# A change to a kernel

A Trainium2 kernel in Tile. Each change is traced through the code before it is run; then its result is given, and at the end why.

## The inputs

From the reference program:

~~~python
D_MODEL = 2048
BATCH = 1
SEQ = 256
DEPTH = 2
GRID_W = 64
N_MIXERS = 2
HEAD_DIM = 128
A_HEADS = 16
A_KV_HEADS = 4
ROPE_THETA = 10000.0
A_Q_BLOCK = 128
A_QKV_WIDTH = (A_HEADS + 2 * A_KV_HEADS) * HEAD_DIM
B_GROUPS = ((128, 1), (512, 4), (2048, 16))
B_HEADS_PER_GROUP = 8
B_Q_BLOCK = 64
B_WIDTH = len(B_GROUPS) * B_HEADS_PER_GROUP * HEAD_DIM
B_QKV_WIDTH = 3 * B_WIDTH
REL_BUCKETS = 32
REL_MAX_DISTANCE = 1024
D_FF = 5632
CONV_WIDTH = 3
EPS = 1e-6
NEG_INF = -1e30
N_A_LAYERS = (DEPTH + 1) // 2
N_B_LAYERS = DEPTH // 2
kernel_name = "hybrid_axial_gqa_dilated_convffn_encoder"
_drawn_inputs = setup_inputs
def setup_inputs(seed: int = 0) -> dict:
    key = jax.random.key(seed)
    ks = jax.random.split(key, 16)
    f32 = jnp.float32
    nrm = lambda k, shape, sc: jax.random.normal(k, shape, f32) * sc
    return {
        "x": jax.random.normal(ks[0], (BATCH, SEQ, D_MODEL), f32),
        "a_w_qkv": nrm(ks[1], (N_A_LAYERS, D_MODEL, A_QKV_WIDTH), D_MODEL ** -0.5),
        "a_w_o": nrm(ks[2], (N_A_LAYERS, A_HEADS * HEAD_DIM, D_MODEL), (A_HEADS * HEAD_DIM) ** -0.5),
        "a_q_gain": 1.0 + nrm(ks[3], (N_A_LAYERS, HEAD_DIM), 0.02),
        "a_k_gain": 1.0 + nrm(ks[4], (N_A_LAYERS, HEAD_DIM), 0.02),
        "b_w_qkv": nrm(ks[5], (N_B_LAYERS, D_MODEL, B_QKV_WIDTH), D_MODEL ** -0.5),
        "b_w_o": nrm(ks[6], (N_B_LAYERS, B_WIDTH, D_MODEL), B_WIDTH ** -0.5),
        "rel_bias": nrm(ks[7], (REL_BUCKETS, len(B_GROUPS) * B_HEADS_PER_GROUP), 0.5),
        "mix_norm": 1.0 + nrm(ks[8], (DEPTH, D_MODEL), 0.02),
        "ffn_norm": 1.0 + nrm(ks[9], (DEPTH, D_MODEL), 0.02),
        "w_up": nrm(ks[10], (DEPTH, D_MODEL, 2 * D_FF), D_MODEL ** -0.5),
        "conv_w": nrm(ks[11], (DEPTH, CONV_WIDTH, 2 * D_FF), CONV_WIDTH ** -0.5),
        "conv_b": nrm(ks[12], (DEPTH, 2 * D_FF), 0.01),
        "w_down": nrm(ks[13], (DEPTH, D_FF, D_MODEL), D_FF ** -0.5),
        "final_norm": 1.0 + nrm(ks[14], (D_MODEL,), 0.02),
    }
def setup_inputs(seed=0):
    import zlib
    import numpy as np
    out = dict(_drawn_inputs(seed))
    spreads = {}
    factors = {'a_q_gain': 8.0,
     'a_k_gain': 8.0,
     'mix_norm': 8.0,
     'conv_b': 5.507,
     'final_norm': 21.625,
     'ffn_norm': 4.929,
     'rel_bias': 3.565}
    for name, (base, spread) in spreads.items():
        noise = np.random.default_rng([zlib.crc32(name.encode()), seed]).standard_normal(out[name].shape)
        drawn = base * np.exp(spread * noise) if base else spread * noise
        out[name] = __import__('jax').numpy.asarray(drawn.astype(out[name].dtype))
    for name, factor in factors.items():
        out[name] = (out[name] * factor).astype(out[name].dtype)
    return out
~~~

## The kernel

This version passes the check below.

~~~python
from contextlib import ExitStack
import concourse.bass as bass
import concourse.tile as tile
from concourse import mybir
from concourse._compat import with_exitstack
F32 = mybir.dt.float32
F32R = mybir.dt.float32r
AF = mybir.ActivationFunctionType
ALU = mybir.AluOpType
AX = mybir.AxisListType
P = 128
D = 2048
NT = 256
NKT = D // P
EPS = 1e-6
NPAIR = 11
HALVES = ((0, 6), (6, 11))
SCALE = 128.0 ** -0.5
NRAW, NHL = 3, 3
AHEAD = 30
NWARM = 11
@with_exitstack
def tile_encoder(ctx: ExitStack, tc: tile.TileContext, x, xT, w_a, w_ao, q_gain, k_gain, w_b, w_bo,
                 rel_bias, gains, w_up, conv, w_down, final_norm, rope, ident_c, onehot, out):
    nc = tc.nc
    PS = bass.MemoryType.PSUM
    cpool = ctx.enter_context(tc.tile_pool(name="cpool", bufs=1))
    hpool = ctx.enter_context(tc.tile_pool(name="hpool", bufs=1))
    spool = ctx.enter_context(tc.tile_pool(name="spool", bufs=1))
    small = ctx.enter_context(tc.tile_pool(name="small", bufs=2))
    accp = ctx.enter_context(tc.tile_pool(name="accp", bufs=4, space=PS))
    psp = ctx.enter_context(tc.tile_pool(name="psp", bufs=4, space=PS))
    dpool = ctx.enter_context(tc.tile_pool(name="dpool", bufs=1, space=bass.MemoryType.DRAM))
    ident = cpool.tile([P, P], F32, name="ident")
    gain = cpool.tile([P, 4, NKT], F32, name="gain")
    nc.scalar.dma_start(gain, gains)
    nc.gpsimd.dma_start(ident, ident_c)
    h = hpool.tile([P, 2, D], F32, name="h")
    nhalf = cpool.tile([P, 8], F32, name="nhalf")
    nc.gpsimd.memset(nhalf, -0.5)
    uid = [0]
    def nm(s):
        uid[0] += 1
        return f"{s}_{uid[0]}"
    def ps_tile():
        return psp.tile([P, 512], F32, tag="ps", name=nm("ps"))
    turn = [0]
    def copy(o, i):
        turn[0] ^= 1
        if turn[0]:
            nc.scalar.activation(o, i, AF.Copy)
        else:
            nc.vector.tensor_copy(o, i)
    pending = []
    def start(gen):
        if next(gen, StopIteration) is not StopIteration:
            pending.append(gen)
    def step():
        while pending:
            if next(pending[0], StopIteration) is not StopIteration:
                return
            pending.pop(0)
    def drain():
        while pending:
            step()
    def feed(accs, lhs, wap, first, last, by_m=False, pieces=1):
        raw = spool.tile([P, 4, 512], F32, tag="raw", name=nm("raw"), bufs=NRAW)
        rawf, w = raw.rearrange("p a c -> p (a c)"), 2048 // pieces
        for i in range(pieces):
            nc.sync.dma_start(rawf[:, i * w:(i + 1) * w], wap[:, i * w:(i + 1) * w])
        def mms(order):
            for m, kt in order:
                (wh, wl), j = hls[kt // 2], kt % 2
                xh, xl = lhs[kt]
                st, sp = first and kt == 0, last and kt == 3
                c = slice(m * P, (m + 1) * P)
                nc.tensor.matmul(accs[m], xh[:, c], wh[:, j, :], start=st, stop=False)
                nc.tensor.matmul(accs[m], xh[:, c], wl[:, j, :], start=False, stop=False)
                nc.tensor.matmul(accs[m], xl[:, c], wh[:, j, :], start=False, stop=sp)
        hls = []
        for s in range(2):
            wh = spool.tile([P, 2, 512], F32R, tag="wh", name=nm("wh"), bufs=NHL)
            wl = spool.tile([P, 2, 512], F32R, tag="wl", name=nm("wl"), bufs=NHL)
            r = raw[:, 2 * s:2 * s + 2, :]
            with tc.high_priority(offset=AHEAD):
                nc.scalar.activation(wh, r, AF.Copy)
                nc.vector.tensor_tensor(wl, r, wh.bitcast(F32), ALU.subtract)
            hls.append((wh, wl))
            if not by_m:
                mms([(m, kt) for kt in (2 * s, 2 * s + 1) for m in range(2)])
                step()
        if by_m:
            mms([(m, kt) for m in range(2) for kt in range(4)])
    def new_acc():
        return [accp.tile([P, 512], F32, tag="acc", name=nm("acc")) for _ in range(2)]
    def project(w, n, lhs, kgs, by_m=False):
        accs = new_acc()
        for i, kg in enumerate(kgs):
            end = i == len(kgs) - 1
            feed(accs, [lhs[4 * kg + j] for j in range(4)], w[n, kg], i == 0, end, by_m and end)
        return accs
    def project2(w, n0, n1, lhs, kgs, late, first_done, hook=None):
        a0, a1 = new_acc(), new_acc()
        early = len(kgs) - late
        for k, part in enumerate((range(early), range(early, len(kgs)))):
            if k == 1:
                drain()
            for accs, n in ((a0, n0), (a1, n1)):
                for i in part:
                    kg = kgs[i]
                    if hook is not None:
                        hook(n == n0, kg)
                    feed(accs, [lhs[4 * kg + j] for j in range(4)], w[n, kg], i == 0, i == len(kgs) - 1,
                         pieces=2 if hook is not None and i == 0 and n == n0 else 1)
                if k == 1 and n == n0:
                    first_done(a0)
        return a1
    def split(hi, lo, src):
        if lo is None:
            copy(hi, src)
            return
        nc.scalar.activation(hi, src, AF.Copy)
        nc.vector.tensor_tensor(lo, src, hi.bitcast(F32), ALU.subtract)
    def split_scaled(hi, lo, src, sc):
        nc.scalar.activation(hi, src, AF.Copy, scale=sc)
        if lo is None:
            return
        nc.vector.scalar_tensor_tensor(lo, src, sc, hi.bitcast(F32), ALU.mult, ALU.subtract)
    def mm3(o, lhsT, rhs, ls, rs, start, stop):
        (lh, ll), (rh, rl) = lhsT, rhs
        if ll is None:
            nc.tensor.matmul(o, lh[ls], rh[rs], start=start, stop=stop)
            return
        nc.tensor.matmul(o, lh[ls], rh[rs], start=start, stop=False)
        nc.tensor.matmul(o, lh[ls], rl[rs], start=False, stop=False)
        nc.tensor.matmul(o, ll[ls], rh[rs], start=False, stop=stop)
    def pair_tile(pool, shape, tag, bufs=1, whole=False):
        if whole:
            return pool.tile(shape, F32, tag=tag + "h", name=nm(tag), bufs=bufs), None
        return tuple(pool.tile(shape, F32R, tag=tag + c, name=nm(tag + c), bufs=bufs) for c in "hl")
    def new_slot(kt):
        return (hpool.tile([P, NT], F32R, tag=f"ah{kt}", name=nm("ah")),
                hpool.tile([P, NT], F32R, tag=f"al{kt}", name=nm("al")))
    def new_slots(kts):
        return {kt: new_slot(kt) for kt in kts}
    def sumsq_cols(ss, n, junk):
        for m in range(2):
            nc.scalar.activation(junk(), h[:, m, n * 512:(n + 1) * 512], AF.Square,
                                 accum_out=ss[:, m, n:n + 1])
    def transpose_cols(hT, n, g):
        for kp in range(2):
            if kp:
                yield
            t = ps_tile()
            for j in range(2):
                kt = 4 * n + 2 * kp + j
                for m in range(2):
                    nc.tensor.transpose(t[:, j * NT + m * P:j * NT + (m + 1) * P],
                                        h[:, m, kt * P:(kt + 1) * P], ident)
            for j in range(2):
                kt = 4 * n + 2 * kp + j
                hi = hpool.tile([P, NT], F32R, tag=f"xh{kt}", name=nm("xh"))
                lo = hpool.tile([P, NT], F32R, tag=f"xl{kt}", name=nm("xl"))
                split_scaled(hi, lo, t[:, j * NT:(j + 1) * NT], gain[:, g, kt:kt + 1])
                hT[kt] = (hi, lo)
    def late_transpose(hT, n, g):
        for _ in range(2):
            yield
        yield from transpose_cols(hT, n, g)
    def rsqrt_mean(dst, ss, n):
        w = ss.shape[-1]
        ms = small.tile([P, w], F32, tag="ms", name=nm("ms"))
        nc.vector.tensor_scalar(ms, ss, 1.0 / n, EPS, op0=ALU.mult, op1=ALU.add)
        nc.gpsimd.tensor_tensor(dst, ms, nhalf[:, :w], ALU.pow)
    warm = spool.tile([P, 2, 512], F32R, tag="wl", name="warm", bufs=NHL)
    nc.vector.memset(warm[:, 0, :].bitcast(F32), 0.0)
    wps = ps_tile()
    for _ in range(NWARM):
        nc.tensor.matmul(wps, warm[:, 0, :P], warm[:, 0, :], start=True, stop=True)
    def finish_rstd(ss):
        tot = small.tile([P, 2], F32, tag="tot", name=nm("tot"))
        nc.vector.tensor_reduce(tot, ss, axis=AX.X, op=ALU.add)
        rstd = small.tile([P, 2], F32, tag="rstd", name=nm("rstd"))
        rsqrt_mean(rstd, tot, D)
        return rstd
    def add_residual(accs, n):
        for m in range(2):
            hs = h[:, m, n * 512:(n + 1) * 512]
            nc.vector.tensor_tensor(hs, accs[m], hs, ALU.add)
    def new_ss():
        return small.tile([P, 2, 4], F32, tag="ss", name=nm("ss"))
    def junk_of(pool):
        return lambda: pool.tile([P, 512], F32, tag="junk", name=nm("junk"))
    def ffn(l, hT, ss_in, g_next, last, side=None):
        with tc.tile_pool(name=nm("fpool"), bufs=1) as fp:
            junk = junk_of(fp)
            cw = fp.tile([P, 4, 2 * NPAIR * 4], F32, name=nm("cw"))
            nc.gpsimd.dma_start(cw, conv[l])
            rstd = finish_rstd(ss_in)
            part = small.tile([P, 2], F32, tag="part", name=nm("part"), bufs=1)
            hTn, ss = {}, new_ss()
            if last:
                fin = fp.tile([P, D], F32, name="fin")
                nc.gpsimd.dma_start(fin, final_norm.partition_broadcast(P))
            def up_post(accs, blk, cv, after=None):
                us = []
                for m in range(2):
                    u = fp.tile([P, 512], F32, tag="us", name=nm("us"), bufs=4)
                    nc.scalar.activation(u, accs[m], AF.Copy, scale=rstd[:, m:m + 1])
                    us.append(u)
                yield
                for cp in range(2):
                    yield
                    t = ps_tile()
                    for j in range(2):
                        c = 2 * cp + j
                        for m in range(2):
                            nc.tensor.transpose(t[:, j * NT + m * P:j * NT + (m + 1) * P],
                                                us[m][:, c * P:(c + 1) * P], ident)
                    for j in range(2):
                        c = 2 * cp + j
                        ct = blk * 4 + c
                        s = t[:, j * NT:(j + 1) * NT]
                        o = cv[:, c, :]
                        nc.scalar.activation(o, s, AF.Identity, bias=cw[:, 3, ct:ct + 1],
                                             scale=cw[:, 1, ct:ct + 1])
                        for d0, d1, s0, tap in ((P, NT, 0, 0), (1, P, P, 0), (0, P, P, 2), (P, NT - 1, 1, 2)):
                            nc.vector.scalar_tensor_tensor(o[:, d0:d1], s[:, s0:s0 + d1 - d0],
                                                           cw[:, tap, ct:ct + 1], o[:, d0:d1],
                                                           ALU.mult, ALU.add)
                if after is not None:
                    yield
                    after()
            def glu(cg, cv, slots, k0):
                nc.scalar.activation(cg, cg, AF.Silu)
                nc.vector.tensor_tensor(cg, cg, cv, ALU.mult)
                for c in range(4):
                    hi, lo = slots[k0 + c]
                    split(hi, lo, cg[:, c, :])
            kgs = list(range(4))
            for hf, (p0, p1) in enumerate(HALVES):
                slots = {}
                for p in range(p0, p1):
                    slots.update(new_slots(range(4 * (p - p0), 4 * (p - p0) + 4)))
                    cg, cv = (fp.tile([P, 4, NT], F32, tag=t, name=nm(t), bufs=2) for t in ("cg", "cv"))
                    def after(cg=cg, cv=cv, slots=slots, k0=4 * (p - p0)):
                        glu(cg, cv, slots, k0)
                    if p == 0:
                        va = project2(w_up[l], p, NPAIR + p, hT, kgs, 1,
                                      lambda a, p=p, cg=cg: start(up_post(a, p, cg)))
                    else:
                        start(up_post(project(w_up[l], p, hT, kgs), p, cg))
                        va = project(w_up[l], NPAIR + p, hT, kgs)
                    start(up_post(va, NPAIR + p, cv, after))
                    if p == 1 and side is not None:
                        side()
                def done(accs, n):
                    if hf == 1 and last:
                        for m in range(2):
                            cols = slice(n * 512, (n + 1) * 512)
                            hs = h[:, m, cols]
                            nc.vector.tensor_tensor(hs, accs[m], hs, ALU.add)
                            if n < 3:
                                nc.scalar.activation(junk(), hs, AF.Square, accum_out=ss[:, m, n:n + 1])
                                nc.gpsimd.tensor_tensor(hs, hs, fin[:, cols], ALU.mult)
                            else:
                                nc.vector.scalar_tensor_tensor(junk(), hs, 1.0, hs, ALU.mult, ALU.mult,
                                                               accum_out=ss[:, m, n:n + 1])
                                finish(m)
                        if n == 2:
                            nc.vector.tensor_reduce(part, ss[:, :, :3], axis=AX.X, op=ALU.add)
                            nc.vector.tensor_scalar(part, part, 1.0 / D, EPS, op0=ALU.mult, op1=ALU.add)
                        return
                    add_residual(accs, n)
                    if hf == 1:
                        sumsq_cols(ss, n, junk)
                        start(late_transpose(hTn, n, g_next))
                def finish(m):
                    ms = small.tile([P, 1], F32, tag="ms", name=nm("ms"))
                    nc.vector.tensor_scalar(ms, ss[:, m, 3:4], 1.0 / D, part[:, m:m + 1],
                                            op0=ALU.mult, op1=ALU.add)
                    r = small.tile([P, 1], F32, tag="rstd", name=nm("rstd"))
                    nc.gpsimd.tensor_tensor(r, ms, nhalf[:, :1], ALU.pow)
                    for n in (3, 0, 1, 2):
                        hs = h[:, m, n * 512:(n + 1) * 512]
                        if n == 3:
                            nc.vector.scalar_tensor_tensor(hs, hs, r, fin[:, n * 512:(n + 1) * 512],
                                                           ALU.mult, ALU.mult)
                        elif n == 0 or m == 0:
                            nc.scalar.activation(hs, hs, AF.Copy, scale=r)
                        else:
                            nc.vector.tensor_scalar(hs, hs, r, None, op0=ALU.mult)
                        eng = nc.scalar if m == 1 and n % 2 == 0 else nc.sync
                        eng.dma_start(out.rearrange("(p m) c -> m p c", m=2)[m, :, n * 512:(n + 1) * 512], hs)
                np_ = p1 - p0
                wd = w_down[l][:, p0:p1]
                done(project2(wd, 0, 1, slots, list(range(np_)), 1, lambda a: done(a, 0)), 1)
                for n in (2, 3):
                    done(project(wd, n, slots, list(range(np_)), last and hf == 1 and n == 3), n)
        return hTn, ss
    def out_proj(w, slots, kgs, late, g_next, junk):
        hTn, ss = {}, new_ss()
        def done(accs, n):
            add_residual(accs, n)
            sumsq_cols(ss, n, junk)
            start(late_transpose(hTn, n, g_next))
        done(project2(w, 0, 1, slots, kgs, late, lambda a: done(a, 0)), 1)
        for n in (2, 3):
            done(project(w, n, slots, kgs), n)
        return hTn, ss
    def evac_scaled(pool, accs, rstd, bufs=2):
        o = pool.tile([P, 2, 512], F32, tag="stg", name=nm("stg"), bufs=bufs)
        for m in range(2):
            nc.scalar.activation(o[:, m, :], accs[m], AF.Copy, scale=rstd[:, m:m + 1])
        return o
    def evac_split(pool, accs, rstd, whole=False):
        hi, lo = pair_tile(pool, [P, 2, 512], "v", 1, whole)
        for m in range(2):
            split_scaled(hi[:, m, :], lo if lo is None else lo[:, m, :], accs[m], rstd[:, m:m + 1])
        return hi, lo
    def heads_T(o, s):
        for hp in range(2):
            if hp:
                yield
            t = ps_tile()
            for j in range(2):
                for m in range(2):
                    i = 2 * hp + j
                    nc.tensor.transpose(t[:, j * NT + m * P:j * NT + (m + 1) * P],
                                        s[:, m, i * P:(i + 1) * P], ident)
            hi, lo = (v if v is None else v[:, 2 * hp:2 * hp + 2, :].rearrange("p a c -> p (a c)") for v in o)
            split(hi, lo, t)
    def mixer_a():
        with tc.tile_pool(name="apool", bufs=1) as ap:
            junk = junk_of(ap)
            hT, ss_in = {}, new_ss()
            kgs = list(range(4))
            rp = ap.tile([P, 2, 2, P], F32, name="rp")
            gbs = [ap.tile([P, P], F32, name=f"gb{i}") for i in range(2)]
            tabs = {}
            rstd = []
            def tables():
                nc.sync.dma_start(rp, rope)
                for (nme, g), gb in zip((("k", k_gain), ("q", q_gain)), gbs):
                    nc.sync.dma_start(gb, g.partition_broadcast(P))
                    ct = ap.tile([P, 2, P], F32, name="ct_" + nme)
                    st = ap.tile([P, 2, P], F32, name="st_" + nme)
                    gv = gb.rearrange("p (f e c) -> p f e c", f=2, e=2)
                    for m in range(2):
                        nc.gpsimd.tensor_tensor(ct[:, m, :], rp[:, 0, m, :], gb, ALU.mult)
                        so = st[:, m, :].rearrange("p (f e c) -> p f e c", f=2, e=2)
                        si = rp[:, 1, m, :].rearrange("p (f e c) -> p f e c", f=2, e=2)
                        for e in range(2):
                            nc.gpsimd.tensor_tensor(so[:, :, e, :], si[:, :, e, :], gv[:, :, 1 - e, :], ALU.mult)
                    tabs[nme] = (ct, st)
            def load_xT(n):
                xt = ap.tile([P, 4, NT], F32, tag=("qTh", "qTl", "vh", "vl")[n], name=nm("xt"))
                nc.sync.dma_start(xt, xT[:, 4 * n:4 * n + 4, :])
                for j in range(4):
                    kt = 4 * n + j
                    hT[kt] = (hpool.tile([P, NT], F32R, tag=f"xh{kt}", name=nm("xh")),
                              hpool.tile([P, NT], F32R, tag=f"xl{kt}", name=nm("xl")))
                    split_scaled(*hT[kt], xt[:, j, :], gain[:, 0, kt:kt + 1])
            def load_x(n):
                nc.sync.dma_start(h[:, :, n * 512:(n + 1) * 512],
                                  x[:, n * 512:(n + 1) * 512].rearrange("(p m) c -> p m c", m=2))
                sumsq_cols(ss_in, n, junk)
            def hook(first_block, kg):
                if first_block and kg < 3:
                    load_xT(kg)
                elif first_block:
                    load_x(2)
                    load_x(3)
                    rstd.append(finish_rstd(ss_in))
                elif kg == 0:
                    load_xT(3)
                elif kg == 1:
                    load_x(0)
                    tables()
                elif kg == 2:
                    load_x(1)
            def qk_post(accs, which):
                s = evac_scaled(ap, accs, rstd[0], 1)
                ct, st = tabs[which]
                ssq = small.tile([P, 8], F32, tag="ssq", name=nm("ssq"))
                r = small.tile([P, 8], F32, tag="rqk", name=nm("rqk"), bufs=3)
                ro = ap.tile([P, 2, 512], F32, tag="ro", name=nm("ro"))
                t2 = ap.tile([P, 2, 512], F32, tag="t2", name=nm("t2"))
                sq = ap.tile([P, 2, 512], F32, tag="sq", name=nm("sq"))
                for m in range(2):
                    nc.scalar.activation(sq[:, m, :], accs[m], AF.Square, scale=rstd[0][:, m:m + 1])
                rv, sv = (t.rearrange("p m (a c) -> p m a c", a=4) for t in (ro, s))
                nc.vector.tensor_tensor(rv, sv, ct[:, :, None, :].to_broadcast([P, 2, 4, P]), ALU.mult)
                for m in range(2):
                    t5, s5 = (t[:, m, :].rearrange("p (a f e c) -> p a f e c", a=4, f=2, e=2) for t in (t2, s))
                    st5 = st[:, m, :].rearrange("p (f e c) -> p f e c", f=2, e=2)
                    for e in range(2):
                        nc.gpsimd.tensor_tensor(t5[:, :, :, e, :], s5[:, :, :, 1 - e, :],
                                                st5[:, None, :, e, :].to_broadcast([P, 4, 2, 32]), ALU.mult)
                nc.vector.tensor_tensor(ro, ro, t2, ALU.add)
                nc.vector.tensor_reduce(ssq, sq.rearrange("p m (a c) -> p (m a) c", a=4), axis=AX.X, op=ALU.add)
                rsqrt_mean(r, ssq, P)
                return ro, r
            slots = new_slots(range(16))
            kT = pair_tile(ap, [P, 4, NT], "kT")
            def k_gen(accs):
                ro, rk = qk_post(accs, "k")
                for m in range(2):
                    kv = ro[:, m, :].rearrange("p (a c) -> p a c", a=4)
                    nc.vector.tensor_tensor(kv, kv, rk[:, 4 * m:4 * m + 4, None].to_broadcast([P, 4, P]),
                                            ALU.mult)
                yield
                yield
                yield from heads_T(kT, ro)
            va = project2(w_a, 4, 5, hT, kgs, 1, lambda a: start(k_gen(a)), hook)
            v = evac_split(ap, va, rstd[0])
            def attend(g, accs):
                ro, rq = qk_post(accs, "q")
                nc.vector.tensor_scalar(rq, rq, SCALE, None, op0=ALU.mult)
                rqv = rq.rearrange("p (m a) -> p m a", m=2)
                qT = pair_tile(ap, [P, 4, NT], "qT")
                yield
                yield
                yield
                for _ in heads_T(qT, ro):
                    pass
                prs, pTs, ots = {}, {}, {}
                for k in range(6):
                    yield
                    if k < 4:
                        i = k
                        s = ps_tile()
                        for m in range(2):
                            mm3(s[:, m * NT:(m + 1) * NT], qT, kT,
                                (slice(None), i, slice(m * P, (m + 1) * P)), (slice(None), g), True, True)
                        mx = small.tile([P, 2], F32, tag="mx", name=nm("mx"), bufs=3)
                        nc.vector.tensor_reduce(mx, s.rearrange("p (m c) -> p m c", m=2), axis=AX.X,
                                                op=ALU.max, negate=True)
                        nc.vector.tensor_tensor(mx, mx, rqv[:, :, i], ALU.mult)
                        pr = ap.tile([P, 2, NT], F32, tag="pr", name=nm("pr"), bufs=2)
                        l = small.tile([P, 2], F32, tag="l", name=nm("l"), bufs=3)
                        for m in range(2):
                            nc.scalar.activation(pr[:, m, :], s[:, m * NT:(m + 1) * NT], AF.Exp,
                                                 bias=mx[:, m:m + 1], scale=rq[:, 4 * m + i:4 * m + i + 1],
                                                 accum_out=l[:, m:m + 1])
                        nc.vector.reciprocal(l, l)
                        for m in range(2):
                            nc.vector.tensor_scalar(pr[:, m, :], pr[:, m, :], l[:, m:m + 1], None, op0=ALU.mult)
                        prs[i] = pr
                    if 1 <= k < 5:
                        i = k - 1
                        pr = prs.pop(i)
                        t = ps_tile()
                        for m in range(2):
                            for kt in range(2):
                                nc.tensor.transpose(t[:, kt * NT + m * P:kt * NT + (m + 1) * P],
                                                    pr[:, m, kt * P:(kt + 1) * P], ident)
                        pTs[i] = pair_tile(ap, [P, 2 * NT], "pT", 2)
                        split(pTs[i][0], pTs[i][1], t)
                    if k >= 2:
                        i = k - 2
                        pT = pTs.pop(i)
                        if i % 2 == 0:
                            ot = ps_tile()
                        j = i % 2
                        for kt in range(2):
                            mm3(ot[:, j * NT:(j + 1) * NT], v, pT,
                                (slice(None), kt, slice(g * P, (g + 1) * P)),
                                (slice(None), slice(kt * NT, (kt + 1) * NT)), kt == 0, kt == 1)
                        hi, lo = slots[4 * g + i]
                        split(hi, lo, ot[:, j * NT:(j + 1) * NT])
            for g in range(4):
                start(attend(g, project(w_a, g, hT, kgs)))
            return out_proj(w_ao, slots, kgs, 1, 1, junk)
    scr0 = dpool.tile([8, P, 512], F32, name="scr0")
    scr1 = dpool.tile([16, P, 256], F32, name="scr1")
    def bias_lines():
        with tc.tile_pool(name="lpool", bufs=1) as lp:
            oh = lp.tile([P, 1024], F32, name="oh")
            nc.gpsimd.dma_start(oh, onehot)
            rb = lp.tile([P, 24], F32, name="rb")
            nc.gpsimd.memset(rb, 0.0)
            nc.gpsimd.memset(rb[32:33, :], -1e30)
            nc.gpsimd.dma_start(rb[:32, :], rel_bias)
            lh = lp.tile([P, 24, 32], F32, name="lh")
            nc.vector.tensor_copy(lh, rb[:, :, None].to_broadcast([P, 24, 32]))
            for b in range(6):
                c0, w = ((0, 512), (512, 256), (768, 256))[b // 2]
                t = ps_tile()
                nc.tensor.matmul(t[:, :w], lh[:, 4 * b:4 * b + 4, :].rearrange("p a r -> p (a r)"),
                                 oh[:, c0:c0 + w], start=True, stop=True)
                ln = lp.tile([P, 512], F32, tag="ln", name=nm("ln"), bufs=2)
                nc.vector.tensor_copy(ln[:, :w], t[:, :w])
                dst = scr0[4 * b:4 * b + 4] if b < 2 else scr1[4 * (b - 2):4 * (b - 2) + 4]
                for i in range(4):
                    nc.gpsimd.dma_start(dst[:, 32 * i:32 * i + 32, :], ln[:, :w])
    def mixer_b(hT, ss_in):
        with tc.tile_pool(name="bpool", bufs=1) as bp:
            junk = junk_of(bp)
            rstd = finish_rstd(ss_in)
            slots = {}
            kgs = list(range(4))
            bt0 = bp.tile([P, 4, 2, NT], F32, name="bt0")
            btg = [bp.tile([P, 4, P], F32, name=f"btg{g}") for g in range(2)]
            def biases(hf, g):
                if g == 0:
                    for m in range(2):
                        for b in range(2):
                            rho, sig = divmod(255 + b - m, 2)
                            src = bass.AP(tensor=scr0.tensor,
                                          offset=scr0.offset + 4 * hf * P * 512 + sig * 256 + rho,
                                          ap=[[511, P], [P * 512, 4], [1, P]])
                            nc.gpsimd.dma_start(bt0[:, :, m, b * P:(b + 1) * P], src)
                    return [bt0[:, i] for i in range(4)]
                bt = btg[g - 1]
                src = bass.AP(tensor=scr1.tensor,
                              offset=scr1.offset + ((g - 1) * 8 + 4 * hf) * P * 256 + 127,
                              ap=[[255, P], [P * 256, 4], [1, P]])
                nc.gpsimd.dma_start(bt, src)
                return [bt[:, i] for i in range(4)]
            allp = slice(None)
            for hf in range(2):
                nmx = small.tile([P, 3, 8], F32, tag="nmx", name=nm("nmx"))
                lsum = small.tile([P, 3, 8], F32, tag="lsum", name=nm("lsum"))
                nmv = nmx.rearrange("p g (m a) -> p g m a", m=2)
                probs = []
                e = small.tile([P, 3, 8], F32, tag="e", name=nm("e"))
                def k_gen(accs, kT):
                    ks = evac_scaled(bp, accs, rstd)
                    yield
                    yield
                    yield from heads_T(kT, ks)
                def s_gen(g, accs, kT, bts, nmx=nmx, lsum=lsum, nmv=nmv, probs=probs, e=e):
                    qs = evac_scaled(bp, accs, rstd)
                    qT = pair_tile(bp, [P, 4, NT], "qT", 1, g > 0)
                    yield
                    yield
                    yield from heads_T(qT, qs)
                    W = NT if g == 0 else P
                    for i in range(4):
                        yield
                        s = ps_tile()
                        for m in range(2):
                            ks_ = (allp, i) if g == 0 else (allp, i, slice(m * P, (m + 1) * P))
                            mm3(s[:, m * W:(m + 1) * W], qT, kT, (allp, i, slice(m * P, (m + 1) * P)), ks_,
                                True, True)
                        lg = bp.tile([P, 2, NT], F32, tag="lg", name=nm("lg"), bufs=2)
                        lgv = lg[:, :, :W]
                        b = bts[i] if g == 0 else bts[i][:, None, :].to_broadcast([P, 2, P])
                        nc.vector.scalar_tensor_tensor(lgv, s[:, :2 * W].rearrange("p (m c) -> p m c", m=2),
                                                       SCALE, b, ALU.mult, ALU.add)
                        nc.vector.tensor_reduce(nmv[:, g, :, i], lgv, axis=AX.X, op=ALU.max, negate=True)
                        sl = (2 * g + 1) * 4 + i
                        if g == 0:
                            pr = [hpool.tile([P, NT], F32, tag=f"a{c}{sl}", name=nm("pr")) for c in "hl"]
                        else:
                            pt = hpool.tile([P, NT], F32, tag=f"ah{sl}", name=nm("pr"))
                            pr = [pt[:, :P], pt[:, P:]]
                        for m in range(2):
                            c = 4 * m + i
                            nc.scalar.activation(pr[m], lg[:, m, :W], AF.Exp, bias=nmx[:, g, c:c + 1],
                                                 accum_out=lsum[:, g, c:c + 1])
                        probs.append(pr)
                    if g < 2:
                        return
                    mn = small.tile([P, 8], F32, tag="mn", name=nm("mn"))
                    nc.vector.tensor_tensor(mn, nmx[:, 0, :], nmx[:, 1, :], ALU.min)
                    nc.vector.tensor_tensor(mn, mn, nmx[:, 2, :], ALU.min)
                    nc.vector.tensor_tensor(e, mn[:, None, :].to_broadcast([P, 3, 8]), nmx, ALU.subtract)
                    nc.scalar.activation(e, e, AF.Exp)
                    nc.vector.tensor_tensor(lsum, lsum, e, ALU.mult)
                    nc.vector.tensor_tensor(mn, lsum[:, 0, :], lsum[:, 1, :], ALU.add)
                    nc.vector.tensor_tensor(mn, mn, lsum[:, 2, :], ALU.add)
                    nc.vector.reciprocal(mn, mn)
                    nc.vector.tensor_tensor(e, e, mn[:, None, :].to_broadcast([P, 3, 8]), ALU.mult)
                def v_gen(g, accs, hf=hf, probs=probs, e=e):
                    v = evac_split(bp, accs, rstd, g > 0)
                    pTs = {}
                    yield
                    for k in range(5):
                        yield
                        if k < 4:
                            i = k
                            pr = probs[4 * g + i]
                            t = ps_tile()
                            for m in range(2):
                                c = 4 * m + i
                                nc.vector.tensor_scalar(pr[m], pr[m], e[:, g, c:c + 1], None, op0=ALU.mult)
                                for kt in range(2 if g == 0 else 1):
                                    nc.tensor.transpose(t[:, kt * NT + m * P:kt * NT + (m + 1) * P],
                                                        pr[m][:, kt * P:(kt + 1) * P], ident)
                            pT = pTs[i] = pair_tile(bp, [P, 2 * NT], "pT", 2, g > 0)
                            n = 2 * NT if g == 0 else NT
                            split(pT[0][:, :n], pT[1] if pT[1] is None else pT[1][:, :n], t[:, :n])
                        if k >= 1:
                            i = k - 1
                            j = i % 2
                            pT = pTs.pop(i)
                            if j == 0:
                                o = ps_tile()
                            for kt in range(2):
                                vs = (allp, kt, slice(i * P, (i + 1) * P))
                                if g == 0:
                                    mm3(o[:, j * NT:(j + 1) * NT], v, pT, vs,
                                        (allp, slice(kt * NT, (kt + 1) * NT)), kt == 0, kt == 1)
                                else:
                                    mm3(o[:, j * NT + kt * P:j * NT + (kt + 1) * P], v, pT, vs,
                                        (allp, slice(kt * P, (kt + 1) * P)), True, True)
                            sl = (2 * g + hf) * 4 + i
                            slots[sl] = new_slot(sl)
                            hi, lo = slots[sl]
                            split(hi, lo, o[:, j * NT:(j + 1) * NT])
                for g in range(3):
                    bts = biases(hf, g)
                    ka = project(w_b, 6 * g + 2 + hf, hT, kgs)
                    kT = pair_tile(bp, [P, 4, NT], "kT", 1, g > 0)
                    start(k_gen(ka, kT))
                    start(s_gen(g, project(w_b, 6 * g + hf, hT, kgs), kT, bts))
                for g in range(3):
                    start(v_gen(g, project(w_b, 6 * g + 4 + hf, hT, kgs)))
            return out_proj(w_bo, slots, [0, 2, 4, 1, 3, 5], 3, 3, junk)
    hT, ss = mixer_a()
    hT, ss = ffn(0, hT, ss, 2, False, bias_lines)
    hT, ss = mixer_b(hT, ss)
    ffn(1, hT, ss, None, True)
def _bucket(rel):
    import numpy as np
    nb, exact = 16, 8
    n = np.abs(rel)
    nf = np.maximum(n, 1).astype(np.float32)
    big = exact + (np.log(nf / np.float32(exact)) / np.float32(np.log(1024 / exact))
                   * np.float32(nb - exact)).astype(np.int32)
    big = np.minimum(big, nb - 1)
    return np.where(rel > 0, nb, 0) + np.where(n < exact, n, big)
def _constants():
    import numpy as np
    t = np.arange(NT)
    inv = (np.float32(10000.0) ** (-np.arange(32, dtype=np.float32) / np.float32(32))).astype(np.float32)
    rope = np.zeros((P, 2, 2, P), np.float32)
    for half, pos in ((0, t // 64), (1, t % 64)):
        ang = pos.astype(np.float32)[:, None] * inv[None, :]
        c, s = np.cos(ang), np.sin(ang)
        b = 64 * half
        for tab, q1, q2 in ((0, c, c), (1, -s, s)):
            rope[:, tab, :, b:b + 64] = np.concatenate([q1, q2], axis=1).reshape(P, 2, 64)
    oh = np.zeros((P, 1024), np.float32)
    pos = np.arange(512)
    rel = pos - 255
    row = np.where(np.abs(rel) <= 64, _bucket(rel), 32)
    oh[row, (pos % 2) * 256 + pos // 2] = 1.0
    pos = np.arange(255)
    rel = 2 * (pos - 127)
    for c, dil in ((512, 4), (768, 16)):
        oh[np.where(rel % dil == 0, _bucket(rel), 32), c + pos] = 1.0
    return rope, np.eye(P, dtype=np.float32), oh
def _pack(w):
    k, n = w.shape
    return w.reshape(k // 512, 4, P, n // 512, 512).transpose(3, 0, 2, 1, 4).reshape(n // 512, k // 512, P, 2048)
def kernel(**inputs):
    import numpy as np
    import concourse.bacc as _bacc
    import concourse.tile as _tile
    from concourse.bass_utils import run_bass_kernel_spmd as _run
    a = {k: np.asarray(v) for k, v in inputs.items()}
    rope, eye, oh = _constants()
    mn, fn = a["mix_norm"], a["ffn_norm"]
    gains = np.stack([mn[0], fn[0], mn[1], fn[1]]).reshape(4, NKT, P).transpose(2, 0, 1)
    conv = np.concatenate([a["conv_w"], a["conv_b"][:, None, :]], axis=1)
    conv = conv.reshape(2, 4, 88, P).transpose(0, 3, 1, 2)
    ins = [
        ("x", a["x"].reshape(NT, D)),
        ("xT", a["x"].reshape(P, 2, NKT, P).transpose(3, 2, 1, 0).reshape(P, NKT, NT)),
        ("w_a", _pack(a["a_w_qkv"][0])),
        ("w_ao", _pack(a["a_w_o"][0])),
        ("q_gain", a["a_q_gain"][0]),
        ("k_gain", a["a_k_gain"][0]),
        ("w_b", _pack(a["b_w_qkv"][0])),
        ("w_bo", _pack(a["b_w_o"][0])),
        ("rel_bias", a["rel_bias"]),
        ("gains", gains),
        ("w_up", np.stack([_pack(a["w_up"][l]) for l in range(2)])),
        ("conv", conv),
        ("w_down", np.stack([_pack(a["w_down"][l]) for l in range(2)])),
        ("final_norm", a["final_norm"]),
        ("rope", rope),
        ("ident", eye),
        ("onehot", oh),
    ]
    nc = _bacc.Bacc("TRN2", target_bir_lowering=False, num_devices=1)
    arrays, args = {}, []
    for name, v in ins:
        v = np.ascontiguousarray(v)
        arrays[f"in_{name}_dram"] = v
        args.append(nc.dram_tensor(f"in_{name}_dram", v.shape, mybir.dt.from_np(v.dtype), kind="ExternalInput").ap())
    args.append(nc.dram_tensor("out_0_dram", (NT, D), F32, kind="ExternalOutput").ap())
    with _tile.TileContext(nc) as tc:
        tile_encoder(tc, *args)
    r = _run(nc, [arrays], core_ids=[0])
    return r.results[0]["out_0_dram"].reshape(1, NT, D)
~~~

## The check

Each version is built for the chip and then run in the instruction-level simulator with its race detector on. The run must end, and the outputs must be finite and agree with the reference within bounds. A version can fail by a data race, a semaphore race, a deadlock, NaN or inf, wrong values, a read of memory that it has not written, or a refusal by the build. The simulator fills memory that was never written with NaN and refuses most reads of bytes that still belong to an earlier tile. Tile gives a tile its slot at its first write; tiles of one tag take their slots in the order in which the code first writes them, while other ready work may be reordered; a deadlock over slots is found when the kernel is built.

## Change 1, to the kernel above

~~~diff
--- before.py
+++ after.py
@@ -194,66 +194,85 @@
     def ffn(l, hT, ss_in, g_next, last, side=None):
         with tc.tile_pool(name=nm("fpool"), bufs=1) as fp:
             junk = junk_of(fp)
-            cw = fp.tile([P, 4, 2 * NPAIR * 4], F32, name=nm("cw"))
-            nc.gpsimd.dma_start(cw, conv[l])
+            shifted = fp.tile([P, 2, 512], F32, name=nm("shifted"))
+            nc.gpsimd.memset(shifted, 0.0)
             rstd = finish_rstd(ss_in)
             part = small.tile([P, 2], F32, tag="part", name=nm("part"), bufs=1)
             hTn, ss = {}, new_ss()
             if last:
                 fin = fp.tile([P, D], F32, name="fin")
                 nc.gpsimd.dma_start(fin, final_norm.partition_broadcast(P))
-            def up_post(accs, blk, cv, after=None):
-                us = []
+            blocks = [b for p in range(NPAIR) for b in (p, NPAIR + p)]
+            rows, taps = [], []
+            def load_row():
+                if blocks:
+                    rows.append(fp.tile([1, 4 * 512], F32, tag="row", name=nm("row")))
+                    nc.gpsimd.dma_start(rows[0], conv[l, blocks.pop(0)])
+            def load_taps():
+                if rows:
+                    taps.append(fp.tile([P, 4, 512], F32, tag="taps", name=nm("taps")))
+                    nc.gpsimd.partition_broadcast(taps[0].rearrange("p a c -> p (a c)"), rows.pop())
+                    load_row()
+            load_row()
+            load_taps()
+            def up_post(accs, cv, gate, after=None):
+                u = fp.tile([P, 2, 512], F32, tag="u", name=nm("u"), bufs=2)
                 for m in range(2):
-                    u = fp.tile([P, 512], F32, tag="us", name=nm("us"), bufs=4)
-                    nc.scalar.activation(u, accs[m], AF.Copy, scale=rstd[:, m:m + 1])
-                    us.append(u)
+                    nc.scalar.activation(u[:, m, :], accs[m], AF.Copy, scale=rstd[:, m:m + 1])
+                nc.sync.dma_start(shifted[1:P, 0, :], u[0:P - 1, 1, :])
+                nc.sync.dma_start(shifted[0:P - 1, 1, :], u[1:P, 0, :])
+                yield
+                w = taps.pop()
+                b = fp.tile([P, 2, 512], F32, tag="b", name=nm("b"))
+                c = fp.tile([P, 2, 512], F32, tag="c", name=nm("c"))
+                nc.gpsimd.tensor_tensor(b, u, w[:, 0:2, :], ALU.mult)
+                nc.gpsimd.tensor_tensor(b, b, w[:, 3:4, :].to_broadcast([P, 2, 512]), ALU.add)
+                nc.vector.tensor_tensor(cv, u, w[:, 2:3, :].to_broadcast([P, 2, 512]), ALU.mult)
+                yield
+                yield
+                nc.vector.tensor_tensor(c, shifted, w[:, 0:2, :], ALU.mult)
+                load_taps()
+                nc.vector.tensor_tensor(cv, cv, c, ALU.add)
+                yield
+                for m in range(2):
+                    nc.vector.tensor_tensor(cv[:, m, :], cv[:, m, :], b[:, 1 - m, :], ALU.add)
+                if gate:
+                    nc.scalar.activation(cv, cv, AF.Silu)
+                if after is not None:
+                    yield from after()
+            def glu(cg, cv, slots, k0):
+                yield
+                nc.vector.tensor_tensor(cg, cg, cv, ALU.mult)
                 yield
                 for cp in range(2):
                     yield
                     t = ps_tile()
                     for j in range(2):
-                        c = 2 * cp + j
                         for m in range(2):
+                            c = 2 * cp + j
                             nc.tensor.transpose(t[:, j * NT + m * P:j * NT + (m + 1) * P],
-                                                us[m][:, c * P:(c + 1) * P], ident)
+                                                cg[:, m, c * P:(c + 1) * P], ident)
                     for j in range(2):
-                        c = 2 * cp + j
-                        ct = blk * 4 + c
-                        s = t[:, j * NT:(j + 1) * NT]
-                        o = cv[:, c, :]
-                        nc.scalar.activation(o, s, AF.Identity, bias=cw[:, 3, ct:ct + 1],
-                                             scale=cw[:, 1, ct:ct + 1])
-                        for d0, d1, s0, tap in ((P, NT, 0, 0), (1, P, P, 0), (0, P, P, 2), (P, NT - 1, 1, 2)):
-                            nc.vector.scalar_tensor_tensor(o[:, d0:d1], s[:, s0:s0 + d1 - d0],
-                                                           cw[:, tap, ct:ct + 1], o[:, d0:d1],
-                                                           ALU.mult, ALU.add)
-                if after is not None:
-                    yield
-                    after()
-            def glu(cg, cv, slots, k0):
-                nc.scalar.activation(cg, cg, AF.Silu)
-                nc.vector.tensor_tensor(cg, cg, cv, ALU.mult)
-                for c in range(4):
-                    hi, lo = slots[k0 + c]
-                    split(hi, lo, cg[:, c, :])
+                        split(*slots[k0 + 2 * cp + j], t[:, j * NT:(j + 1) * NT])
             kgs = list(range(4))
             for hf, (p0, p1) in enumerate(HALVES):
                 slots = {}
                 for p in range(p0, p1):
                     slots.update(new_slots(range(4 * (p - p0), 4 * (p - p0) + 4)))
-                    cg, cv = (fp.tile([P, 4, NT], F32, tag=t, name=nm(t), bufs=2) for t in ("cg", "cv"))
+                    cg = fp.tile([P, 2, 512], F32, tag="cg", name=nm("cg"), bufs=2)
+                    cv = fp.tile([P, 2, 512], F32, tag="cv", name=nm("cv"))
                     def after(cg=cg, cv=cv, slots=slots, k0=4 * (p - p0)):
-                        glu(cg, cv, slots, k0)
+                        return glu(cg, cv, slots, k0)
                     if p == 0:
                         va = project2(w_up[l], p, NPAIR + p, hT, kgs, 1,
-                                      lambda a, p=p, cg=cg: start(up_post(a, p, cg)))
+                                      lambda a, cg=cg: start(up_post(a, cg, True)))
                     else:
-                        start(up_post(project(w_up[l], p, hT, kgs), p, cg))
+                        ga = project(w_up[l], p, hT, kgs)
+                        start(up_post(ga, cg, True))
                         va = project(w_up[l], NPAIR + p, hT, kgs)
-                    start(up_post(va, NPAIR + p, cv, after))
+                    start(up_post(va, cv, False, after))
                     if p == 1 and side is not None:
-                        side()
+                        start(side())
                 def done(accs, n):
                     if hf == 1 and last:
                         for m in range(2):
@@ -485,6 +504,8 @@
             lh = lp.tile([P, 24, 32], F32, name="lh")
             nc.vector.tensor_copy(lh, rb[:, :, None].to_broadcast([P, 24, 32]))
             for b in range(6):
+                for _ in range(4):
+                    yield
                 c0, w = ((0, 512), (512, 256), (768, 256))[b // 2]
                 t = ps_tile()
                 nc.tensor.matmul(t[:, :w], lh[:, 4 * b:4 * b + 4, :].rearrange("p a r -> p (a r)"),
@@ -666,7 +687,7 @@
     mn, fn = a["mix_norm"], a["ffn_norm"]
     gains = np.stack([mn[0], fn[0], mn[1], fn[1]]).reshape(4, NKT, P).transpose(2, 0, 1)
     conv = np.concatenate([a["conv_w"], a["conv_b"][:, None, :]], axis=1)
-    conv = conv.reshape(2, 4, 88, P).transpose(0, 3, 1, 2)
+    conv = conv[:, [0, 2, 1, 3]].reshape(2, 4, 2 * NPAIR, 512).transpose(0, 2, 1, 3).reshape(2, 2 * NPAIR, 1, 2048)
     ins = [
         ("x", a["x"].reshape(NT, D)),
         ("xT", a["x"].reshape(P, 2, NKT, P).transpose(3, 2, 1, 0).reshape(P, NKT, NT)),
~~~

### Trace

1. Hunks in the diff's order.
 - `ffn` setup: `cw` goes. New are `shifted` [P,2,512] (one buffer, zeroed once), the lists `blocks`, `rows` and `taps`, and the tags "row" and "taps", each with the pool's `bufs=1`.
 - `up_post`: the convolution moves to token layout. `u` has tag "u" with `bufs=2`; two SP DMAs write `shifted`; `b`, `c` and `cv` follow, with yields between.
 - `glu`: becomes a generator with multiply, transposes and splits into `slots`.
 - Pair loop: `cg` 2 buffers, `cv` 1 buffer, `start(side())`.
 - `bias_lines`: four yields per block, so it is now a generator.
 - Host: `conv` is reordered to [0,2,1,3] and laid out as [2,22,1,2048].

2. Is the arithmetic right? Row p, column m is token 2p+m, from `x[...].rearrange("(p m) c -> p m c", m=2)`. `shifted[1:P, 0]` takes `u[0:P-1, 1]`, token 2p-1, and `shifted[0:P-1, 1]` takes token 2p+2. `w[:,0]` is tap 0, `w[:,1]` tap 2, `w[:,2]` tap 1 and `w[:,3]` the bias. For m=0: tap0·(2p-1) from `c`, tap1·(2p) from `cv`, tap2·(2p+1) from `b[:,1]`. For m=1 the mirror holds. The edges [0,0] and [127,1] keep the memset zero. The formula closes as correct.

3. Are the taps matched with the blocks? `blocks` is 0, 11, 1, 12, ..., and generators start as gate p, value p. All sections after the first run only at the head of `pending`, so pops happen in that order, and each `load_taps()` precedes the next generator's pop. 11264 = 22·512 columns, and `conv[l, blk]` is [1,2048], matching `row`. This closes.

4. New operands: GpSimd touches only `u`, `w`, `b`, rows and taps, all SBUF. The PSUM read of `accs[m]` stays on ScalarE, and the transposes write `ps_tile()`. The Trainium skill does not describe `partition_broadcast` on GpSimd; nothing printed makes its SBUF operands illegal.

5. Does the space fit in layer 0, with `lpool` open inside `fpool`? Bytes per partition: hpool 16384 + 48·1024 + 32·1024 = 98304. spool 24576 + 12288 + 12288 = 49152. cpool 800. small, padded to 32 bytes per tile, about 1280. fpool 4096 (`shifted`) + 8192 + 8192 + 8192 (`u`) + 4096 + 4096 + 8192 (`cg`) + 4096 + 2048 (`junk`) = 51200. lpool 4096 + 96 + 3072 + 4096 = 11360. The total is 212096. The SBUF page of the Trainium skill gives about 208 KiB usable, 212992. It fits narrowly. Layer 1 has `fin` at 8192 in place of lpool and is smaller.

6. `shifted` has one buffer, yet it is written in the first section, which `start` runs at once, while `nc.vector.tensor_tensor(c, shifted, ...)` runs three resumptions later. Can another first section come between? Name the yields of `up_post`: A after the DMAs, B after the centre tap, C, then `c` and `load_taps()`, then D. From A a gate needs 4 resumptions (B, C, D, end). A value needs 8: B, C, D, E, F, G0, G1, end. A four-feed `project` calls `step()` 8 times; a finished generator falls through to the next one in the same step.

7. First trip, p=0. `project2` drains, feeds a0's last group, then `first_done(a0)` starts gate 0 at A. The last feed of a1 gives 2 steps: gate 0 reaches B, then C. Then `start(up_post(va, cv, False, after))` writes `shifted` from value 0. Gate 0's `c` is traced only in the next project's first step, so it multiplies value 0's neighbours by gate 0's taps. That is already wrong values in 512 gate columns. It does not block here: value 0's `u` has the second slot free.

8. Next trip. Gate 1's project: step 1 gate 0 does `c`; step 2 it ends and value 0 reaches B; by step 8 value 0 is at G1. Gate 1 starts. Value 1's project: step 1 ends value 0 and moves gate 1 to B; gate 1 ends at step 4. Value 1 starts with `pending` empty, then `start(side())` puts `bias_lines` behind it, at yield 1 of 24.

9. Middle trips, layer 0.
 - Gate 2's project: 7 steps bring value 1 to G1; the 8th ends it and moves the side to yield 2. Gate 2 starts behind the side: `u` and `shifted` are written.
 - Value 2's project: side to yield 10. Value 2 starts.
 - Gate 3's project: side to yield 18. Gate 3 starts, the third live `u`.
 - Value 3's project: 6 steps to yield 24; step 7 ends the side and moves gate 2 to B; step 8 moves it to C. Value 3 starts: fourth `u`, and `shifted` again.
 - Gate 4's first step traces gate 2's `c`, followed by `load_taps()` for value 2.

10. Do the slots still resolve in that order? "u" has 2 slots. Gate 2 and value 2 hold them. Gate 3 gets gate 2's slot once gate 2's DMAs, `b` and centre multiply are done, none of which needs `c`; that closes. Value 3's `u` then needs the release of value 2's or of gate 3's. Both are read by `b` and the centre multiply with their own `w`, which is a later "taps" tile.

11. "taps" has one slot. Value 2's taps are first written by `partition_broadcast` only after gate 2's taps are released, and gate 2's `c` reads `w[:, 0:2, :]` of those taps. Gate 2's `c` reads `shifted`, whose latest traced writer is value 3's pair of DMAs. Those read value 3's `u`. The ring is: `u` of value 3 waits for value 2's `u` to be released; that waits for value 2's taps; those wait for gate 2's `c`; that waits for value 3's DMAs; those wait for `u` of value 3. Gate 3's slot is no way out, since gate 3's taps come after value 2's in the same tag.

12. Could reordering break the ring? Every edge is a data dependence or a slot held until its last reader, and same-tag tiles are written in code order. Tracing fixes which write of `shifted` the `c` follows, so no schedule avoids it.

13. Remaining places: `cv` with one buffer is written by value p's centre multiply, after value p-1's `glu` in traced order, so it closes. `lpool` closes with the side generator at value 3's seventh step, well inside `fpool`.

14. Ranking: the slot ring of steps 9 to 11 is certain on every schedule and is met while the kernel is being built. The wrong gate columns of step 7 are also certain, but need a run that never starts. The forecast is a deadlock over the slots of "u" and "taps", closed through the single `shifted`, in layer 0 once the side generator delays gate 2.

Verdict before the run: it deadlocks (chance of passing: 2 in 100).

### Result

The version deadlocked.

~~~text
DeadlockException: Deadlock detected!
Tile taps_811_3900 (needed by I-3901, InstPartitionBroadcast from kernel.py::214) is waiting for a slot of tag 'taps' of pool 'fpool_518' (bufs=1); all of that tag's slots are held by taps_686_3261.
Tile row_812_3902 (needed by I-3903, InstDMACopy from kernel.py::210) is waiting for a slot of tag 'row' of pool 'fpool_518' (bufs=1); all of that tag's slots are held by row_687_3263.
Tile u_795_3864 (needed by I-3865, InstActivation from kernel.py::221) is waiting for a slot of tag 'u' of pool 'fpool_518' (bufs=2); all of that tag's slots are held by u_729_3530, u_766_3699.
Tile acc_836_4054 (needed by I-4062, InstMatmult from kernel.py::77) is waiting for a slot of tag 'acc' of pool 'accp' (bufs=4); all of that tag's slots are held by acc_767_3704, acc_768_3705, acc_806_3879, acc_807_3880.
Tile wh_851_4128 (needed by I-4130, InstActivation from kernel.py::86) is waiting for a slot of tag 'wh' of pool 'spool' (bufs=3); all of that tag's slots are held by wh_839_4058, wh_844_4088, wh_847_4106.
Tile raw_880_4246 (needed by I-4247, InstDMACopy from kernel.py::70) is waiting for a slot of tag 'raw' of pool 'spool' (bufs=3); all of that tag's slots are held by raw_846_4104, raw_855_4152, raw_862_4192.
If the tiles on a line above must be live at the same time, raise bufs= for their tag or give some of them another tag.
  line 717, in kernel: with _tile.TileContext(nc) as tc:
~~~

## Trying a fix

Step 11 found it: `taps_811` waits for `taps_686`, and `u_795` for `u_729` and `u_766`, closed through the single `shifted`. The two DMAs must be traced when their generator heads `pending`; moving the first `yield` above them also cures step 7's wrong gate columns.

~~~diff
--- before.py
+++ after.py
@@ -220,7 +220,7 @@
                 for m in range(2):
                     nc.scalar.activation(u[:, m, :], accs[m], AF.Copy, scale=rstd[:, m:m + 1])
+                yield
                 nc.sync.dma_start(shifted[1:P, 0, :], u[0:P - 1, 1, :])
                 nc.sync.dma_start(shifted[0:P - 1, 1, :], u[1:P, 0, :])
-                yield
                 w = taps.pop()
                 b = fp.tile([P, 2, 512], F32, tag="b", name=nm("b"))
~~~

Sections after the first run one generator at a time, so no other write of `shifted` falls between a block's DMAs and its `c`. The `u` slots then wait only on earlier blocks. Step counts stay: value 4 ends before the down projection's early groups, and `drain()` finishes value 5. No tile is added, so the narrow 212096-byte total stands; that total and a fault hidden behind the build error are the remaining risks. Chance of passing: 88 in 100.

The patched version passed the check.

The pass confirms that the ring over `u` and `taps` is gone and that the values agree; the patched version was not run on a chip. The patch cures the fault and gives up the early start of the two DMAs ahead of a block's turn. "The two DMAs must be traced when their generator heads `pending`" is too strong: a separate `shifted` tile per block, zeroed anew and sharing one slot of a tag, would by the code also give each `c` its own block's rows, though that was not run. "`drain()` finishes value 5" is false: value 5 needs 8 resumptions, and the five early groups of the down projection's first accumulators call `step()` 10 times, so value 5 ends at the eighth and `drain()` finds nothing pending.

## Why change 1 failed

The slot rule decides it: a slot is freed only after its last reader, and tracing fixes which write of `shifted` each `c` follows. This comes from the code and the stated slot rule. Before the change the first section of `up_post` wrote only fresh `us` tiles, and the taps stayed in the one `cw`, so a queued block could not overwrite an older block's data.

On a chip. The build stops while the instructions are being ordered, so no program exists and nothing reaches a chip.

The trace in hindsight. Step 4's list of what GpSimd touches omits `nc.gpsimd.memset(shifted, 0.0)`, which is also on SBUF, so its conclusion stands. Steps 9 to 11 decided it, and their counts hold: the side is at yield 2 after gate 2's project, at 10 after value 2's and at 18 after gate 3's, and value 3's seventh step ends it. Step 5's 212096 bytes also recount, and the check raised no space complaint.

The wrong gate columns of step 7 were never run. They follow from the printed code, and the patched version lacks them, since its DMAs come after the yield. Step 4 left `partition_broadcast` open; the patched version's pass settles that the check accepts it, and nothing about the chip.

To carry over. When a generator's eagerly run first section fills one tile that all the generators share and that a later section reads, count how many other first sections can run between them, including delays from generators queued ahead. Then follow each slot's last reader for a ring.
